# A change to a kernel

A Trainium2 kernel in Tile. Each change is traced through the code before it is run; then its result is given, and at the end why.

## The inputs

From the reference program:

~~~python
D_MODEL = 1024
BATCH = 1
SEQ = 256
DEPTH = 2
N_HEADS = 16
HEAD_DIM = D_MODEL // N_HEADS
CONV_WIDTH = 31
D_FF = ((8 * D_MODEL // 3) + 127) // 128 * 128
N_EXPERTS = 8
TOP_K = 2
Q_BLOCK = 128
EPS = 1e-6
N_A_LAYERS = (DEPTH + 1) // 2
N_B_LAYERS = DEPTH - N_A_LAYERS
N_DENSE = (DEPTH + 1) // 2
N_MOE = DEPTH // 2
FORGET_BIAS_MEAN = 2.0
DEPTH_2 = 1
HEAD_DIM_2 = 64
MIX_WIDTH = D_MODEL
ATT_HEADS = 8
GDN_HEADS = 8
ATT_WIDTH = ATT_HEADS * HEAD_DIM_2
GDN_WIDTH = GDN_HEADS * HEAD_DIM_2
MOBA_BLOCK = 256
MOBA_TOPK = 3
MOBA_QCHUNK = 32
GDN_CHUNK = 64
CONV_WIDTH_2 = 4
D_FF_2 = 4 * D_MODEL
REL_BUCKETS = 32
REL_MAX_EXACT = 16
REL_MAX_DIST = 128
IN_SIZES = [ATT_WIDTH, ATT_WIDTH, ATT_WIDTH, 3 * GDN_WIDTH, GDN_WIDTH, GDN_HEADS, GDN_HEADS]
IN_COLS = sum(IN_SIZES)
_drawn_inputs = setup_inputs
def setup_inputs(seed=0):
    out = dict(first_inputs(seed))
    for name, value in second_inputs(seed + 1).items():
        if name != "x":
            out[name + "_2"] = value
    return out
def setup_inputs(seed=0):
    import zlib
    import numpy as np
    out = dict(_drawn_inputs(seed))
    spreads = {}
    factors = {}
    for name, (base, spread) in spreads.items():
        noise = np.random.default_rng([zlib.crc32(name.encode()), seed]).standard_normal(out[name].shape)
        drawn = base * np.exp(spread * noise) if base else spread * noise
        out[name] = __import__('jax').numpy.asarray(drawn.astype(out[name].dtype))
    for name, factor in factors.items():
        out[name] = (out[name] * factor).astype(out[name].dtype)
    return out
~~~

## The kernel

This version passes the check below. Parts that the changes do not touch are left out, as marked.

~~~python
from contextlib import ExitStack
import concourse.bass as bass
import concourse.tile as tile
from concourse import mybir
from concourse._compat import with_exitstack
F32 = mybir.dt.float32
F32R = mybir.dt.float32r
I32 = mybir.dt.int32
AF = mybir.ActivationFunctionType
ALU = mybir.AluOpType
AX = mybir.AxisListType
P = 128
T = 256
D = 1024
KD = D // P
FF = 2816
FF2 = 4096
NE = 8
# ... lines 19 to 22 left out
SPAN = CW + 1 - 4 + T
# ... lines 24 to 27 left out
def _const_tables():
    import numpy as np
    p = np.arange(P)
    eye = np.eye(P, dtype=np.float32)
# ... lines 32 to 34 left out
    def put(name, a):
        nonlocal pos
        a = np.ascontiguousarray(a, dtype=np.float32).reshape(P, -1)
        cols[name] = (pos, pos + a.shape[1])
        parts.append(a)
        pos += a.shape[1]
    put("ident", eye)
    put("flip", eye[::-1])
# ... lines 43 to 46 left out
    put("causT", np.where(p[None, :] >= p[:, None], 0.0, NEG))
    put("iota", np.tile(1 + p[None, :], (P, 1)))
    ind = np.zeros((P, 8, 16))
    for b in range(8):
        ind[:64, b, 2 * b] = 1
        ind[64:, b, 2 * b + 1] = 1
    put("ind", ind)
    e = np.arange(NE)
    put("low", np.tile((e[None, :] < e[:, None]).reshape(1, 64), (P, 1)))
    put("qsc", np.where(p < 8, 0.125, 1.0)[:, None])
    put("eps", np.full((P, 1), EPS))
    nmain = pos
# ... lines 59 to 73 stand in the diff
    large = 16 + (np.log(np.maximum(dd, 1).astype(np.float32) / np.float32(16)) / np.float32(math.log(128 / 16))
                  * np.float32(16)).astype(np.int32)
    large = np.minimum(large, 31)
    bucket = np.where(dd < 16, dd, large)
    oh = np.zeros((32, 2, 384), np.float32)
    oh[:, 0] = (np.arange(32)[:, None] == bucket[None, :]) * (d >= 0)[None, :]
    oh[:8, 1] = np.where(d >= 0, 0.0, NEG)[None, :]
    sel = np.zeros((48, 8, P), np.float32)
    for b in range(8):
# ... lines 83 to 86 left out
    level = np.concatenate(lparts, axis=1)
    return main, cols, level, lv, oh.reshape(32, 768), sel.reshape(48, 8 * P)
_MAIN, _COLS, _LEVEL, _LV, _OH, _SEL = _const_tables()
@with_exitstack
def kernel_body(ctx: ExitStack, tc: tile.TileContext, ins: dict, out: bass.AP):
    nc = tc.nc
    pe, act, dve, pool = nc.tensor, nc.scalar, nc.vector, nc.gpsimd
    cpool = ctx.enter_context(tc.tile_pool(name="consts", bufs=1))
# ... lines 95 to 101 left out
    def nm(s):
        uid[0] += 1
        return f"{s}_{uid[0]}"
    def b4(s, dt=F32, cols=1024):
        return apool.tile([P, cols], dt, tag="b4", name=nm(s))
    def bank(s, tag="mm"):
        return psum.tile([P, 512], F32, tag=tag, name=nm(s))
    def wk(s, cols, dt=F32, rows=P):
        if cols <= 256:
            return kpool.tile([rows, cols], dt, tag="t1", name=nm(s), bufs=7)
        assert cols <= 518
        return kpool.tile([rows, cols], dt, tag="t2", name=nm(s), bufs=9)
    def sm(s, cols, rows=P, bufs=None):
        return spool.tile([rows, cols], F32, tag=s, name=nm(s), **({"bufs": bufs} if bufs else {}))
    def f(ap):
        return ap.bitcast(F32)
    def v3(t, n):
        return t.rearrange("p (a b) -> p a b", b=n)
    def mm(o, l, r, start, stop):
        pe.matmul(o, l, r, start=start, stop=stop, skip_group_check=True)
    def mm3(o, L, R, first, last):
        mm(o, L[0], R[0], first, False)
        mm(o, L[0], R[1], False, False)
        mm(o, L[1], R[0], False, last)
    def tt(o, a, b, op, eng=None):
        return (eng or dve).tensor_tensor(out=o, in0=a, in1=b, op=op)
    def stt(o, a, s, b, op0, op1, **kw):
        return dve.scalar_tensor_tensor(o, a, s, b, op0=op0, op1=op1, **kw)
# ... lines 130 to 133 left out
    def split(hi, lo, src, eng=None):
        act.activation(hi, src, AF.Copy)
        tt(lo, src, f(hi), ALU.subtract, eng)
# ... lines 137 to 140 left out
    for tb in range(2):
# ... lines 142 to 145 left out
    def C(name):
        a, b = _COLS[name]
        return cm[:, a:b]
    ident = C("ident")
# ... lines 150 to 162 left out
    def bc4(s, name):
        t = b4(s)
        late(lambda: bcast_load(t, ins["rows"][_ROWS.index(name):_ROWS.index(name) + 1, :], D))
        return t
# ... lines 167 to 177 left out
    def wraw(ap):
        raw = wpool.tile([P, 2048], F32, tag="raw", name=nm("raw"), bufs=RAW_BUFS)
        nc.sync.dma_start(raw, ap)
        return [raw[:, c:c + CV] for c in range(0, 2048, CV)]
# ... lines 182 to 186 left out
    def wload(ap, n, eng=None, raw=None, act_slots=False):
        raw = raw or wraw(ap)
        H, L = [], []
        for e, r in zip(eng if isinstance(eng, tuple) else (eng, eng), raw):
            if act_slots:
                hi, lo = b4("whi", F32R), b4("wlo", F32R)
            else:
                hi = wpool.tile([P, CV], F32R, tag="whi", name=nm("whi"), bufs=HL_BUFS)
                lo = wpool.tile([P, CV], F32R, tag="wlo", name=nm("wlo"), bufs=HL_BUFS)
            with ExitStack() as order:
                for i in hold:
                    order.enter_context(tc.issue_after(i))
                split(hi, lo, r, e)
            for j in range(0, CV, n):
                H.append(hi[:, j:j + n])
                L.append(lo[:, j:j + n])
        return H, L
    def wcols(w, c, eng=None):
        return wload(w[c], 256, eng)
    def wrows(w, c, eng=None):
        return wload(w[c], D, eng)
# ... lines 208 to 215 left out
        ps_ = [bank(tag)[:, :T] for _ in range(2)]
# ... lines 217 to 220 left out
    def lin_small(w, n, hT, R, scale=1.0):
# ... lines 222 to 226 left out
        ps_ = bank("psm")
# ... lines 228 to 233 left out
    def lin_tok(ps_, W, hT, n=256):
        for tb in range(2):
# ... lines 236 to 247 left out
    def new_acc():
        return [[bank("acc", "acc") for _ in range(2)] for _ in range(2)]
    def rsqrt_mean(ss, tb, scale=1.0 / D):
# ... lines 251 to 265 left out
    class Feed:
# ... lines 267 to 291 left out
        def take(self, key, make):
            w = self.pre.pop(key, make)
            return w() if callable(w) else w
# ... lines 295 to 322 left out
        def R(self, scale=1.0):
# ... lines 324 to 332 left out
        def R2(self, scale=1.0):
# ... lines 334 to 338 left out
        for tb in range(2):
# ... lines 340 to 349 left out
    def add_residual(acc, x, nxt):
        new = [b4("x") for _ in range(2)]
        def done(tb, nh):
# ... lines 353 to 357 left out
    def add_normed(acc, g, x, nxt):
        new = [b4("x") for _ in range(2)]
        mg = [b4("mg") for _ in range(2)]
        ss = [sm(f"pss{tb}", 2) for tb in range(2)]
        def done(tb, nh):
            c = slice(nh * 512, (nh + 1) * 512)
            square_sum(ss[tb][:, nh:nh + 1], acc[tb][nh])
            if nh == 0:
                ts(ss[tb][:, 0:1], ss[tb][:, 0:1], 1.0 / D, EPS, ALU.mult, ALU.add)
            else:
                sv, r = sm("psv", 1), sm(f"rstdp{tb}", 1)
                stt(sv, ss[tb][:, 1:2], 1.0 / D, ss[tb][:, 0:1], ALU.mult, ALU.add)
                pool.tensor_tensor(out=r, in0=sv, in1=mhalf, op=ALU.pow)
            tt(mg[tb][:, c], acc[tb][nh], g[:, c], ALU.mult)
            if nh == 0:
                return
            for h in range(2):
                c = slice(h * 512, (h + 1) * 512)
                stt(new[tb][:, c], mg[tb][:, c], r, x[tb][:, c], ALU.mult, ALU.add)
                if not nxt:
                    (nc.sync if h else nc.scalar).dma_start(out[tb * P:(tb + 1) * P, c], new[tb][:, c])
            if nxt and tb:
                for t in range(2):
                    for h in range(2):
                        nxt.piece(t, h, new[t])
        return new, done
    rsel = []
    def row_sel():
        if not rsel:
            rsel.append(cpool.tile([P, 16], F32R, name="rsel"))
            for r0 in range(0, P, 32):
                pool.tensor_copy(rsel[0][r0:r0 + 32], ident[0:32, 0:16])
        return rsel[0]
    def two_parts(src, n):
        t = wk("parts", T, F32R, rows=64)
        pool.tensor_copy(t[0:32], ident[0:32, P - 1:P].to_broadcast([32, T]))
        act.activation(t[0:n], src, AF.Copy)
        tt(t[32:32 + n], src, f(t[0:n]), ALU.subtract)
        return t[0:32 + n]
    def softplus_into(dst, y, n, rows=P):
        ab = sm("sp_a", n, rows, bufs=1)
        stt(ab, y, -1.0, y, ALU.mult, MX)
        e = sm("sp_e", n, rows, bufs=1)
        act.activation(e, ab, AF.Exp, scale=-1.0)
        z = sm("sp_z", n, rows, bufs=1)
        ts(z, e, 2.0, None, ALU.add)
# ... lines 404 to 409 left out
        for c in (15, 13, 11, 9, 7, 5, 3):
            stt(a, a, 1.0 / c, z2, ALU.add, ALU.mult)
        stt(a, a, 1.0, z, ALU.add, ALU.mult)
        m = sm("sp_m", n, rows, bufs=1)
        ts(m, y, 0.0, None, MX)
        stt(dst, a, 2.0, m, ALU.mult, ALU.add)
# ... lines 416 to 418 left out
    def mixer_consts(step):
        if step == 0:
            gfin[0] = bc4("gfin", "final_norm")
            ohn = mixc["ohn"] = apool.tile([32, 768], F32, tag="b4", name="ohn")
            late(lambda: pool.dma_start(ohn, ins["c_oh"]))
            mixc["rb"] = sm("rb", 8, 32, bufs=1)
            late(lambda: pool.dma_start(mixc["rb"], ins["rel_bias_2"]))
            mixc["lev"] = b4("lev")
            late(lambda: pool.dma_start(mixc["lev"][:, :_LEVEL.shape[1]], ins["c_level"]))
            mixc["hsel0"] = apool.tile([48, 8 * P], F32, tag="b4", name="hsel0")
            late(lambda: pool.dma_start(mixc["hsel0"], ins["c_sel"]))
        elif step == 1:
# ... lines 431 to 433 left out
            p1 = bank("rel")
            mm(p1[:8, :384], mixc["rb"], ohn[:, :384], True, True)
            r1 = wk("relrow", 384, rows=8)
            tt(r1, p1[:8, :384], ohn[:8, 384:768], ALU.add)
            scr = dpool.tile([8, 384], F32, name="relscr")
            pool.dma_start(scr, r1)
            sa = scr[:, :]
            mixc["tmp"] = [b4("reltmp") for _ in range(2)]
            for i in range(2):
                pool.dma_start(v3(mixc["tmp"][i], 256), bass.AP(tensor=sa.tensor, offset=sa.offset + i * 4 * 384,
                                                                ap=[[1, P], [384, 4], [1, 256]]))
        else:
            mixc["rel"] = [b4("relB") for _ in range(2)]
            for i in range(2):
                for c in range(2):
# ... lines 449 to 460 stand in the diff
            else:
                finish(acc, Wi, kt, False, done)
    dp = (dve, pool)
    W_IN_ENG = [dve] * 8
    CONV_DVE, CONV_PE = (0, 1, 2), (3, 4, 5, 6, 7)
    def conv_block(x, feed, nxt):
        hT = feed.views[0]
        w_in = ins["conv_w_in"]
        us = [b4("u", cols=2 * (CPAD + T)) for _ in range(4)]
# ... lines 470 to 474 left out
        co = [b4("co") for _ in range(2)]
# ... lines 476 to 478 left out
        nc.sync.dma_start(w4, ins["taps4"])
        eye = w4[:, 256:288][:, None, :].to_broadcast([P, 32, 32])
        def taps_dve(cb, j0=0, j1=CW):
            for j in range(j0, j1):
                if j:
                    stt(cv[cb], uv[cb][:, j + 1:j + 1 + T], dw(j, cb), cv[cb], ALU.mult, ALU.add)
                else:
                    ts(cv[cb], uv[cb][:, 1:1 + T], dw(0, cb), V("conv_b_dw", cb), ALU.mult, ALU.add)
        def shift(cb, scr):
            U = wpool.tile([P, 2048], F32, tag="raw", name=nm("ush"), bufs=RAW_BUFS)[:, :4 * SPAN]
            base = scr[:, cb % 2 * (CPAD + T):(cb % 2 + 1) * (CPAD + T)]
            row = 2 * (CPAD + T)
            for s_ in range(4):
                src = bass.AP(tensor=base.tensor, offset=base.offset + s_, ap=[[row, 32], [32 * row, 4], [1, SPAN]])
                pool.dma_start(v3(U[s_ * 32:(s_ + 1) * 32], SPAN), src)
            shifted[cb] = v3(U, SPAN)
        def taps_pe(cb):
# ... lines 496 to 500 left out
            act.activation(cv[cb], pc[:, :T], AF.Identity, bias=V("conv_b_dw", cb))
        for i in range(4):
            ps_ = [bank("pa"), bank("pg")]
            for j in range(2):
                lin_feat(ps_[j], feed.take(("in", 4 * j + i), lambda: wcols(w_in, 4 * j + i, W_IN_ENG[2 * i + j])), hT)
            for c in range(2):
                cb = 2 * i + c
                sg = kpool.tile([P, T], F32, tag="R", name=nm("sg"), bufs=2)
                sig = act.activation(sg, ps_[1][:, c * T:(c + 1) * T], AF.Sigmoid, bias=V("conv_b_in", 8 + cb))
                stt(uv[cb][:, CPAD:], ps_[0][:, c * T:(c + 1) * T], V("conv_b_in", cb), sg, ALU.add, ALU.mult)
            on_pe = [cb for cb in (2 * i, 2 * i + 1) if cb in CONV_PE]
            if on_pe:
                scr = dpool.tile([P, 2 * (CPAD + T)], F32, name=f"uscr{i}")
                pool.dma_start(scr, us[i])
                for cb in on_pe:
                    shift(cb, scr)
                    diag[cb] = b4("diag")
                    tt(v3(diag[cb], 32), eye, w4[:, cb * 32:(cb + 1) * 32][:, :, None].to_broadcast([P, 32, 32]), ALU.mult)
        hold[:] = [sig.ins]
# ... lines 520 to 526 left out
    def conv_tail(x, cv, co, s4, nxt):
# ... lines 528 to 541 left out
        pr = bank("plr")
        for tb in range(2):
# ... lines 544 to 554 left out
        for tb in range(2):
# ... lines 556 to 559 left out
        acc = new_acc()
        new, done = add_residual(acc, xb, nxt)
# ... lines 562 to 564 left out
    def ffn_block(x, feed, nxt):
        hT = feed.views[0]
        wg, wu, wd = ins["ffn_w_gate"], ins["ffn_w_up"], ins["ffn_w_down"]
        acc = new_acc()
        n = FF // 256
        new, done = add_residual(acc, x, nxt)
        pend = None
        def down(c, kt):
            W = wrows(wd, c)
# ... lines 574 to 579 left out
        for c in range(n):
# ... lines 581 to 593 left out
            pend = (c, [(hi[:, j * T:(j + 1) * T], lo[:, j * T:(j + 1) * T]) for j in range(2)])
        down(*pend)
        return new
    def att_scores(hp, qT, kT, add_bias, mask_of):
        res = []
        for j in range(2):
            h = 2 * hp + j
            s = slice(j * 64, (j + 1) * 64)
            ps_ = bank("sc")
            if add_bias:
                add_bias(ps_[:, 0:384], h)
            mm(ps_[:, 0:P], qT[s, 0:P], kT[s, 0:P], not add_bias, True)
            mm(ps_[:, P:P + T], qT[s, P:T], kT[s, :], not add_bias, True)
            sc = wk("sc", 384)
            mx = sm("mx", 2)
            m0, m1 = mask_of(h)
            dve.tensor_tensor_reduce(out=sc[:, 0:P], in0=ps_[:, 0:P], in1=m0, scale=1.0, scalar=-3.0e38,
                                     op0=ALU.add, op1=MX, accum_out=mx[:, 0:1])
            dve.tensor_tensor_reduce(out=sc[:, P:], in0=ps_[:, P:P + T], in1=m1, scale=1.0, scalar=-3.0e38,
                                     op0=ALU.add, op1=MX, accum_out=mx[:, 1:2])
            ts(mx, mx, -1.0, None, ALU.mult)
            se = sm("se", 2)
            act.activation(sc[:, 0:P], sc[:, 0:P], AF.Exp, bias=mx[:, 0:1], accum_out=se[:, 0:1])
            act.activation(sc[:, P:], sc[:, P:], AF.Exp, bias=mx[:, 1:2], accum_out=se[:, 1:2])
            dve.reciprocal(out=se, in_=se)
            ts(sc[:, 0:P], sc[:, 0:P], se[:, 0:1], None, ALU.mult)
            ts(sc[:, P:], sc[:, P:], se[:, 1:2], None, ALU.mult)
            res.append(sc)
        return res
    def att_values(hp, probs, vtok, ohi, olo):
        po = bank("po", "acc")
        pTs = []
        for j in range(2):
            pt = bank("pt")
            for i in range(3):
                pe.transpose(pt[:, i * P:(i + 1) * P], probs[j][:, i * P:(i + 1) * P], ident)
            pT = wk("pT", 384)
            act.activation(pT, pt[:, :384], AF.Copy)
            pTs.append(pT)
        for j in range(2):
            s = slice(j * 64, (j + 1) * 64)
            vc = slice((2 * hp + j) * 64, (2 * hp + j + 1) * 64)
            mm(po[s, 0:T], vtok[0][:, vc], pTs[j][:, 0:T], True, False)
            mm(po[s, P:T], vtok[1][:, vc], pTs[j][:, T:384], False, True)
        split(ohi, olo, po[:, :T])
    def forget_block(x, feed, nxt):
# ... lines 640 to 645 left out
        ohi, olo = hT_tiles("o")
        oT = hT_view(ohi, olo)
# ... lines 648 to 652 left out
        pend = {}
# ... lines 654 to 690 left out
        def v_chunk(i):
            ps_ = bank("pv")
            lin_tok(ps_, wcols(w_kvf, 4 + i), hkv)
            for tb in range(2):
                act.activation(vt[tb][:, i * 256:(i + 1) * 256], ps_[:, tb * 256:(tb + 1) * 256], AF.Copy,
                               scale=feed.rs[tb])
# ... lines 697 to 706 left out
        for step in "q0 s0 s1 q1 o0 v1 o1 s2 s3 k2 o2 q2 o3 v2 s4 s5 k3 o4 q3 o5 s6 s7 v3 o6 o7".split():
            {"k": k_chunk, "q": q_chunk, "v": v_chunk, "s": scores, "o": values}[step[0]](int(step[1]))
        acc = new_acc()
        new, done = add_residual(acc, x, nxt)
# ... lines 711 to 749 left out
    def moe_block(x, feed, nxt):
# ... lines 751 to 755 left out
        for tb in range(2):
# ... lines 757 to 763 left out
        g4, e4 = [t.rearrange("p (t a b) -> p t a b", t=2, a=NE) for t in (gt_, eq_)]
# ... lines 765 to 776 left out
        def one_hots(e):
            G = [wk("G", T, F32R) for _ in range(2)]
# ... lines 779 to 807 left out
        def scatter(acc, yhi, ylo, GT, gate, bk, after=None):
# ... lines 809 to 821 left out
        def overflow():
# ... lines 823 to 831 left out
            def run():
                most = nc.values_load(cint[0:1, 0:1], min_val=0, max_val=T, skip_runtime_bounds_check_because=
                                      "a count of at most 256 tokens, used in a comparison only")
                with tc.If(most > P):
# ... lines 836 to 842 left out
                    g2, xh, xl, wh, wl, mt = [b4("ov", F32R) for _ in range(6)]
                    wr, sg = b4("ovw"), b4("ovs")[:, 0:256]
                    pka = sm("pke", 4, bufs=1)
                    r2 = sm("rs2", 1, bufs=1)
                    p1, p2 = bank("ov"), bank("ov")
# ... lines 848 to 852 left out
                    with tc.For_i(0, NE) as ev:
# ... lines 854 to 858 left out
                        def half(w, c, h):
                            if w is moe_gu:
                                src = w[bass.ds(ev, 1)].rearrange("e c h p n -> (e c h) p n")[2 * c + h // 2]
                            else:
                                src = w[bass.ds(ev, 1)].rearrange("e c p n -> (e c) p n")[c]
# ... lines 864 to 918 left out
        pend = None
        start(0)
        for e in range(NE):
            for c in range(NCH):
                J = jobs[e]
                pgu = bank("pgu")
                for m in range(2):
                    W = feed.take((m, e, c), lambda: wload(moe_gu[e][c][m], 512))
                    for j in range(4):
                        k = 4 * m + j
                        mm3(pgu, (J["xg"][0][k], J["xg"][1][k]), (W[0][j], W[1][j]), k == 0, k == KD - 1)
                    if m == 0 and pend:
                        transposes(pend)
                sg = wk("msg", 256)
                gated(sg, pgu, J["r"])
                if pend:
                    down(pend)
                pend = dict(e=e, c=c, sg=sg)
                if (e, c) == (0, 0):
# ... lines 938 to 940 left out
                    for tb in range(2):
                        cc = slice(tb * NE, (tb + 1) * NE)
                        ts(nm1[:, tb:tb + 1], m8[:, tb * NE:tb * NE + 1], -1.0, None, ALU.mult)
                        act.activation(ex[:, cc], lg[:, cc], AF.Exp, bias=nm1[:, tb:tb + 1])
                        stt(gates[:, cc], ex[:, cc], 1.0, sel[:, cc], ALU.mult, ALU.mult, accum_out=den[:, tb:tb + 1])
# ... lines 946 to 955 left out
        transposes(pend)
        if nxt:
            nxt.load()
        down(pend)
        return x
    class FinalFeed(Feed):
# ... lines 962 to 967 left out
        def stat(self, tb, x):
# ... lines 969 to 976 left out
            r2 = rsqrt_mean(q, f"g{tb}")
            r = sm(f"rr{tb}", 1)
            tt(r, r1, r2, ALU.mult)
            self.xg[tb], self.r1[tb], self.rs[tb] = xg, r1, r
        def base(self):
            for tb in range(2):
                ts(self.xg[tb], self.xg[tb], self.r1[tb], None, ALU.mult)
            return self.xg
    def mixer_block(x, feed, nxt):
        hT = feed.views[0]
# ... lines 987 to 997 stand in the diff
        def gdn_chunk(i):
            ps_ = bank("pqkv")
            lin_feat(ps_, chunk(6 + i), hT)
            pad = wk("cpad", 2 * (T + 3))
            p3_ = pad.rearrange("p (c t) -> p c t", c=2)
            pool.memset(p3_[:, :, 0:3], 0.0)
            tt(p3_[:, :, 3:], v3(ps_, T), feed.R2(), ALU.mult)
            for c in range(2):
                cb = 2 * i + c
                o = qkv[i // 2][:, ((i % 2) * 2 + c) * T:((i % 2) * 2 + c + 1) * T]
                ts(o, p3_[:, c, 0:T], V("conv_w_2", cb), None, ALU.mult)
                for j in range(1, 4):
                    stt(o, p3_[:, c, j:j + T], V("conv_w_2", j * 12 + cb), o, ALU.mult, ALU.add)
            o = qkv[i // 2][:, (i % 2) * 512:(i % 2 + 1) * 512]
            act.activation(o, o, AF.Silu)
        def gate_chunk(i):
            ps_ = bank("pz")
            lin_feat(ps_, chunk(12 + i), hT)
            z = zs[:, i * 512:(i + 1) * 512]
            tt(v3(z, T), v3(ps_, T), feed.R2(), ALU.mult)
            act.activation(z, z, AF.Silu)
        def qk_chunk(m, i):
            ps_ = bank("paq")
            lin_feat(ps_, chunk(2 * m + i), hT)
            tt(v3((aq, ak)[m][:, i * 512:(i + 1) * 512], T), v3(ps_, T), feed.R2(1.0 if m else 0.125), ALU.mult)
        def v_chunk(i):
            ps_ = bank("pav")
            lin_tok(ps_, chunk(4 + i), hT)
# ... lines 1026 to 1034 stand in the diff
        for tb in range(2):
            pe.transpose(pab[:, tb * 16:(tb + 1) * 16], abT[:16, tb * P:(tb + 1) * P], ident[0:16, 0:16])
        ya = sm("ya", 16, bufs=1)
        beta = sm("beta", 16, bufs=1)
        pab3 = v3(pab[:, :32], 16)
        tt(v3(ya, 8), pab3[:, :, 0:8], dtb[:, None, :].to_broadcast([P, 2, 8]), ALU.add)
        act.activation(v3(beta, 8), pab3[:, :, 8:16], AF.Sigmoid)
        gg = sm("gg", 16, bufs=1)
        softplus_into(gg, ya, 16)
# ... lines 1044 to 1052 stand in the diff
        mm(pg[:, 16:24], C("ones"), gg[:, 0:8], True, True)
        mm(pg[:8, 256:384], gg[:, 0:8], C("tri"), True, True)
        mm(pg[:8, 384:512], gg[:, 8:16], C("tri"), True, True)
        ngc = sm("ngc", 16, bufs=1)
        ts(ngc, pg[:, 0:16], -1.0, None, ALU.mult)
# ... lines 1058 to 1071 stand in the diff
                b = i * 4 + c
                mm(pn[:16, :T], v3(C("ind"), 16)[:, b, :], sqs[i][:, c * T:(c + 1) * T], b == 0, b == 7)
        rn = wk("rn", T, rows=16)
        act.activation(rn, pn[:16, :T], AF.Sqrt, bias=C("eps")[:16])
# ... lines 1076 to 1082 stand in the diff
                for cc in range(2):
                    b = i * 4 + c + cc
# ... lines 1085 to 1220 stand in the diff
        for b in range(4):
            mm(pn2[:8, :T], v3(C("ind"), 16)[:, b, 0:8], osq[:, b * T:(b + 1) * T], b == 0, b == 3)
        rn2 = wk("rn2", T, rows=8)
        act.activation(rn2, pn2[:8, :T], AF.Sqrt, scale=1.0 / 64, bias=C("eps")[:8])
# ... lines 1225 to 1244 stand in the diff
        return bass.AP(tensor=a.tensor, offset=a.offset, ap=[a.ap[0], [2 * P, 2], [1, P]])
    def mlp_block(x, feed, nxt):
        hT = feed.views[0]
        gp = bc4("gpost", "post_mlp_norm_2")
        wu, wd = ins["w_up_2"], ins["w_down_2"]
        acc = new_acc()
        n = FF2 // 256
        new, done = add_normed(acc, gp, x, nxt)
        pend = None
        def down(c, kt):
            W = wrows(wd, c)
            if nxt and c == n - 1:
                nxt.load()
            if c < n - 1:
                lin_rows(acc, W, kt, c == 0)
            else:
                finish(acc, W, kt, False, done)
        for c in range(n):
            Wu = feed.take(("u", c), lambda: wcols(wu, c))
            rl = wk("fsg", 512)
            if c == 0:
                for nb, pu in enumerate(lin_first("pu", Wu, hT)):
                    stt(rl[:, nb * T:(nb + 1) * T], pu, 0.0, feed.R(), MX, ALU.mult)
            else:
                pu = bank("pu")
                lin_feat(pu, Wu, hT)
                stt(v3(rl, T), v3(pu, T), 0.0, feed.R2(), MX, ALU.mult)
            tt(rl, rl, rl, ALU.mult, pool)
            hi = wk("fhi", 512, F32R)
            lo = wk("flo", 512, F32R)
            split(hi, lo, rl)
            if pend:
                down(*pend)
            pend = (c, [(hi[:, j * T:(j + 1) * T], lo[:, j * T:(j + 1) * T]) for j in range(2)])
        down(*pend)
        return new
    def feed_of(st):
        fd = {"A": lambda: Feed(gain_of("mix_norm")), "B": lambda: Feed(gain_of("ffn_norm")),
              "C": lambda: Feed(gain_of("kv_norm"), gain_of("mix_norm", KD)), "D": RouteFeed,
              "F": FinalFeed, "G": lambda: Feed(gain_of("pre_mlp_norm_2"))}[st]()
        if st == "A":
            fd.early = {("in", 0): lambda: wcols(ins["conv_w_in"], 0)}
        elif st == "D":
            for i, (m, c) in enumerate(MOE_EARLY):
                ap, n = (moe_d[0][c], D) if m == 2 else (moe_gu[0][c][m], 512)
                key = ("d" if m == 2 else m, 0, c)
                if i < MOE_HL:
                    fd.early[key] = lambda ap=ap, n=n: wload(ap, n)
                else:
                    def later(ap=ap, n=n):
                        raw = wraw_act(ap)
                        return lambda: wload(None, n, None, raw)
# ... lines 1297 to 1304 stand in the diff
              ("G", mlp_block)]
    x, feed = xs, feed_of("A")
    feed.load()
    load_rest()
    feed.whole(x)
    for i, (st, fn) in enumerate(blocks):
        nxt = feed_of(blocks[i + 1][0]) if i + 1 < len(blocks) else None
        x = fn(x, feed, nxt)
        feed = nxt
# ... lines 1314 to 1321 left out
_ROWS = ["conv_b_out", "final_norm", "post_mix_norm_2", "post_mlp_norm_2"]
_SMALL = {"b_f": (0, 16), "router_b": (16, 8), "dt_bias_2": (24, 8), "A_log_2": (32, 8)}
def _lay_out(inputs):
# ... lines 1325 to 1331 left out
    def rows(w):
        lead, n = w.shape[:-2], w.shape[-2] // 256
        return np.moveaxis(w.reshape(lead + (n, 2, P, D)), -3, -2).reshape(lead + (n, P, 2048))
# ... lines 1335 to 1344 left out
    taps4 = np.concatenate([taps4.reshape(P, 256), np.tile(np.eye(32, dtype=np.float32), (4, 1))], axis=1)
    for n, k in _VECS:
        v = g[n].reshape(-1, P) if n != "gdn_norm_w_2" else np.tile(g[n].reshape(1, 64), (1, 2))
        assert v.shape[0] == k
        vec.append(v.T)
    r = np.stack([g[n].reshape(-1) for n in _ROWS])
    smalls = np.concatenate([g[n].reshape(1, -1) for n in _SMALL], axis=1)
    w_in_2 = g["w_in_2"][0]
    feeds = dict(
        x=g["x"][0], vecs=np.concatenate(vec, axis=1), rows=r, smalls=smalls, taps4=taps4, c_main=_MAIN, c_level=_LEVEL, c_oh=_OH, c_sel=_SEL,
        rel_bias_2=g["rel_bias_2"].T, router_w=thin(g["router_w"][0]), w_f=padded(g["w_kvf"][:, 2 * D:]),
        w_ab_2=padded(w_in_2[:, 3584:]), w_kvf=cols(g["w_kvf"][:, :2 * D]), w_in_2=cols(w_in_2[:, :3584]),
        conv_w_in=cols(g["conv_w_in"][0]), w_q=cols(g["w_q"][0]), ffn_w_gate=cols(g["ffn_w_gate"][0]),
        ffn_w_up=cols(g["ffn_w_up"][0]), w_up_2=cols(g["w_up_2"][0]), moe_w_gu=pairs(g["moe_w_gate"][0], g["moe_w_up"][0]),
        conv_w_out=rows(g["conv_w_out"][0]), w_o=rows(g["w_o"][0]),
        ffn_w_down=rows(g["ffn_w_down"][0]), moe_w_down=rows(g["moe_w_down"][0]), w_out_2=rows(g["w_out_2"][0]),
        w_down_2=rows(g["w_down_2"][0]))
    return {k: np.ascontiguousarray(v) for k, v in feeds.items()}
_OUT = ((T, D), "float32")
# ... lines 1364 to 1379 left out
~~~

## The check

Each version is built for the chip and then run in the instruction-level simulator with its race detector on. The run must end, and the outputs must be finite and agree with the reference within bounds. A version can fail by a data race, a semaphore race, a deadlock, NaN or inf, wrong values, a read of memory that it has not written, or a refusal by the build. The simulator fills memory that was never written with NaN and refuses most reads of bytes that still belong to an earlier tile. Tile gives a tile its slot at its first write; tiles of one tag take their slots in the order in which the code first writes them, while other ready work may be reordered; a deadlock over slots is found when the kernel is built.

## Change 1, to the kernel above

~~~diff
--- before.py
+++ after.py
@@ -59,15 +59,12 @@
     lv = {}
     lpos = 0
     lparts = []
-    for s in (1, 2, 4, 8, 16, 32, 64):
-        m = ((p[:, None] // (2 * s)) == (p[None, :] // (2 * s))) & ((p[:, None] // s) % 2 == 0) & (
-            (p[None, :] // s) % 2 == 1)
-        for nm, a in ((("m", s), m), (("mT", s), m.T)):
-            if nm[0] == "m" and s > 1:
-                continue
-            lv[nm] = (lpos, lpos + P)
-            lparts.append(a.astype(np.float32))
-            lpos += P
+    rw, cl = (p % 64)[:, None], np.arange(64)[None, :]
+    for key, a in [("eye", rw == cl)] + [(s, (rw // (2 * s) == cl // (2 * s)) & ((cl // s) % 2 == 0) & ((rw // s) % 2 == 1))
+                                         for s in (1, 2, 4, 8, 16, 32)]:
+        lv[key] = (lpos, lpos + 64)
+        lparts.append(a.astype(np.float32))
+        lpos += 64
     d = 255 - np.arange(384)
     dd = np.maximum(d, 0)
     import math
@@ -449,12 +446,12 @@
                     p2 = bank("rel")
                     mm(p2, C("flip"), mixc["tmp"][i][:, c * 512:(c + 1) * 512], True, True)
                     act.activation(mixc["rel"][i][:, c * 512:(c + 1) * 512], p2, AF.Copy)
-    def rows_all(acc, W, hT, done, nxt, ahead=()):
+    def rows_all(acc, W, hT, done, nxt, ahead=(), begin=0):
         ahead = list(ahead)
-        for i in range(4):
+        for i in range(begin, 4):
             kt = [(hT[0][2 * i + j], hT[1][2 * i + j]) for j in range(2)]
             Wi = ahead.pop(0) if ahead else W(i)
-            if nxt and i == (0 if nxt.soon else 3):
+            if nxt and i == (begin if nxt.soon else 3):
                 nxt.load()
             if i < 3:
                 lin_rows(acc, Wi, kt, i == 0)
@@ -987,11 +984,11 @@
         x = feed.base()
         w = ins["w_in_2"]
         relB, lev, hsel = mixc["rel"], mixc["lev"], mixc["hsel"]
-        def LV(*key):
+        def LV(key, n):
             a, b = _LV[key]
-            return lev[:, a:b]
+            return lev[:, None, a:b].to_broadcast([P, n, 64])
         def chunk(i):
-            return feed.take(("w", i), lambda: wcols(w, i, (dve, pool)))
+            return feed.take(("w", i), lambda: wcols(w, i, dve))
         qkv = [b4("qkv") for _ in range(3)]
         zs = b4("zs")
         aq, ak, av = b4("aq"), b4("ak"), b4("av")
@@ -1026,9 +1023,21 @@
             for tb in range(2):
                 act.activation(av[:, tb * 512 + i * 256:tb * 512 + (i + 1) * 256], ps_[:, tb * 256:(tb + 1) * 256], AF.Copy,
                                scale=feed.rs[tb])
-        gdn_chunk(2)
+        ohi, olo = [b4("ohi", F32R)], [b4("olo", F32R)]
+        def mask_of(h):
+            t = relB[h // 4][:, (h % 4) * T:(h % 4 + 1) * T]
+            return t[:, P:T], t
+        pend = []
+        def att_step(hp):
+            if hp < 4:
+                pend.append((hp, att_scores(hp, aq[:, hp * T:(hp + 1) * T], ak[:, hp * T:(hp + 1) * T], None, mask_of)))
+            if hp > 0:
+                h_, pr = pend.pop(0)
+                o = slice(h_ * T, (h_ + 1) * T)
+                att_values(h_, pr, [av[:, 0:512], av[:, 512:1024]], ohi[0][:, o], olo[0][:, o])
+        qk_chunk(0, 0)
         abT = lin_small(ins["w_ab_2"], 16, hT, feed.R)
-        qk_chunk(0, 0)
+        qk_chunk(1, 0)
         dtb = bc_small("dt_bias_2")
         alog = bc_small("A_log_2")
         pab = bank("pab")
@@ -1044,9 +1053,8 @@
         ea = sm("ea", NH2, bufs=1)
         act.activation(ea, alog, AF.Exp)
         stt(v3(gg, 8), v3(gg, 8), -1.0, ea[:, None, :].to_broadcast([P, 2, 8]), ALU.mult, ALU.mult)
-        gdn_chunk(3)
-        qk_chunk(1, 0)
-        gdn_chunk(0)
+        gdn_chunk(2)
+        v_chunk(0)
         pg = bank("pgc")
         for tb in range(2):
             mm(pg[:, tb * 8:(tb + 1) * 8], C("tri"), gg[:, tb * 8:(tb + 1) * 8], True, True)
@@ -1058,14 +1066,20 @@
         rem = sm("rem", 8, bufs=1)
         tt(rem, pg[:, 16:24], ngc[:, 0:8], ALU.add)
         gcT = two_parts(pg[:8, 256:512], 8)
-        v_chunk(0)
+        att_step(0)
+        gdn_chunk(3)
+        att_step(1)
+        qk_chunk(0, 1)
+        gdn_chunk(0)
+        qk_chunk(1, 1)
+        att_step(2)
         gdn_chunk(1)
-        gate_chunk(0)
-        gdn_chunk(4)
+        v_chunk(1)
+        att_step(3)
         sqs = [b4("gsq") for _ in range(2)]
         for i in range(2):
             act.activation(sqs[i], qkv[i], AF.Square)
-        gdn_chunk(5)
+        gdn_chunk(4)
         pn = bank("pn")
         for i in range(2):
             for c in range(4):
@@ -1076,7 +1090,8 @@
         dve.reciprocal(out=rn, in_=rn)
         ts(rn, rn, C("qsc")[:16], None, ALU.mult)
         rn = two_parts(rn, 16)
-        gate_chunk(1)
+        gdn_chunk(5)
+        att_step(4)
         for i in range(2):
             for c in range(0, 4, 2):
                 ps_ = bank("pbc")
@@ -1085,136 +1100,188 @@
                     mm(ps_[:, cc * T:(cc + 1) * T], hsel[0:48, b * P:(b + 1) * P], rn, True, True)
                 tt(qkv[i][:, c * T:(c + 2) * T], qkv[i][:, c * T:(c + 2) * T], ps_, ALU.mult)
         qk = qkv
-        ohi, olo = [b4("ohi", F32R)], [b4("olo", F32R)]
-        def mask_of(h):
-            t = relB[h // 4][:, (h % 4) * T:(h % 4 + 1) * T]
-            return t[:, P:T], t
-        pend = []
-        def att_step(hp):
-            if hp < 4:
-                pend.append((hp, att_scores(hp, aq[:, hp * T:(hp + 1) * T], ak[:, hp * T:(hp + 1) * T], None, mask_of)))
-            if hp > 0:
-                h_, pr = pend.pop(0)
-                o = slice(h_ * T, (h_ + 1) * T)
-                att_values(h_, pr, [av[:, 0:512], av[:, 512:1024]], ohi[0][:, o], olo[0][:, o])
-        NT = [b4("NT") for _ in range(3)]
-        AT = [b4("AT") for _ in range(3)]
-        def gdn_scores(h):
-            s = slice((h % 2) * 64, (h % 2 + 1) * 64)
-            hc = slice(h * P, (h + 1) * P)
-            c0 = (h // 2) * T
-            qTh = qk[0][s, c0:c0 + T]
-            kTh = qk[1][s, c0:c0 + T]
+        N0 = [b4("N0") for _ in range(4)]
+        N2 = [b4("N2") for _ in range(2)]
+        def part(h, w):
+            if w < 4:
+                o = h % 2 * 512 + w * P
+                return N0[h // 2][:, o:o + P]
+            o = h % 4 * 256 + (w - 4) * P
+            return N2[h // 4][:, o:o + P]
+        def diagonal(b, h):
+            return part(h, 4 * b)
+        def gdn_scores(hp):
+            c0 = hp * T
             pb = bank("pdec")
-            mm(pb[:, :T], row_sel()[0:40, h:h + 1].to_broadcast([40, P]), gcT, True, True)
-            dc = wk("dc", 384)
-            tt(bass_pair(dc), v3(pb[:, :T], P), C("causT")[:, None, :].to_broadcast([P, 2, P]), ALU.add)
-            act.activation(dc[:, 0:P], dc[:, 0:P], AF.Exp, bias=ngc[:, h:h + 1])
-            act.activation(dc[:, P:T], pb[:, P:T], AF.Exp, bias=rem[:, h:h + 1])
-            act.activation(dc[:, T:384], dc[:, T:384], AF.Exp, bias=ngc[:, 8 + h:9 + h])
-            p1, p2 = bank("ps1"), bank("ps2")
-            mm(p1[:, 0:T], kTh[:, 0:P], kTh, True, True)
-            mm(p1[:, T:512], kTh[:, 0:P], qTh, True, True)
-            mm(p2[:, 0:P], kTh[:, P:T], kTh[:, P:T], True, True)
-            mm(p2[:, P:T], kTh[:, P:T], qTh[:, P:T], True, True)
-            for tl, o1, o2 in ((NT, 0, 0), (AT, T, P)):
-                for part in range(2):
-                    stt(tl[part][:, hc], p1[:, o1 + part * P:o1 + (part + 1) * P], beta[:, h:h + 1],
-                        dc[:, part * P:(part + 1) * P], ALU.mult, ALU.mult)
-                stt(tl[2][:, hc], p2[:, o2:o2 + P], beta[:, 8 + h:9 + h], dc[:, T:384], ALU.mult, ALU.mult)
+            p1, p2 = [bank("ps1") for _ in range(2)], [bank("ps2", "acc") for _ in range(2)]
+            for j in range(2):
+                h = 2 * hp + j
+                mm(pb[:, j * T:(j + 1) * T], row_sel()[0:40, h:h + 1].to_broadcast([40, P]), gcT, True, True)
+            kq = [[t[j * 64:(j + 1) * 64, c0:c0 + T] for t in (qk[1], qk[0])] for j in range(2)]
+            for w in range(2):
+                for j in range(2):
+                    mm(p1[j][:, w * T:(w + 1) * T], kq[j][0][:, 0:P], kq[j][w], True, True)
+            for w in range(2):
+                for j in range(2):
+                    mm(p2[j][:, w * P:(w + 1) * P], kq[j][0][:, P:T], kq[j][w][:, P:T], True, True)
+            for j in range(2):
+                h = 2 * hp + j
+                pj = pb[:, j * T:(j + 1) * T]
+                dc = wk("dc", 384)
+                tt(bass_pair(dc), v3(pj, P), C("causT")[:, None, :].to_broadcast([P, 2, P]), ALU.add)
+                act.activation(dc[:, 0:P], dc[:, 0:P], AF.Exp, bias=ngc[:, h:h + 1])
+                act.activation(dc[:, P:T], pj[:, P:T], AF.Exp, bias=rem[:, h:h + 1])
+                act.activation(dc[:, T:384], dc[:, T:384], AF.Exp, bias=ngc[:, 8 + h:9 + h])
+                o = h % 2 * 512
+                stt(v3(N0[h // 2][:, o:o + 512], T), v3(p1[j], T), beta[:, h:h + 1], dc[:, None, 0:T].to_broadcast([P, 2, T]),
+                    ALU.mult, ALU.mult)
+                o = h % 4 * 256
+                stt(v3(N2[h // 4][:, o:o + 256], P), v3(p2[j][:, :T], P), beta[:, 8 + h:9 + h],
+                    dc[:, None, T:384].to_broadcast([P, 2, P]), ALU.mult, ALU.mult)
+        W, V_, WX = b4("Wi"), b4("Vi"), b4("Wx")
+        groups = [(b, g) for g in range(2) for b in range(2)]
+        halves = [slice(0, 64), slice(64, P)]
+        def cols_of(b, g):
+            o = (b * 8 + g * 4) * 64
+            return slice(o, o + 256)
+        def flip_blocks(ps_, src):
+            for i in range(4):
+                for d in halves:
+                    mm(ps_[d, i * 64:(i + 1) * 64], src(i)[d], ident[d, d], True, True)
+        def first_level(g):
+            for b in range(2):
+                cs = cols_of(b, g)
+                pt_ = bank("pi")
+                for i in range(4):
+                    for d in halves:
+                        mm(pt_[d, i * 64:(i + 1) * 64], diagonal(b, g * 4 + i)[d, d], ident[d, d], True, True)
+                tt(v3(V_[:, cs], 64), v3(pt_[:, :256], 64), LV(1, 4), ALU.mult)
+                tt(v3(V_[:, cs], 64), LV("eye", 4), v3(V_[:, cs], 64), ALU.subtract)
+            to_w(g)
+        def to_w(g, last=False):
+            for b in range(2):
+                cs = cols_of(b, g)
+                pt_ = bank("pi")
+                flip_blocks(pt_, lambda i: V_[:, cs.start + i * 64:cs.start + (i + 1) * 64])
+                if last:
+                    act.activation(W[:64, cs], pt_[:64, :256], AF.Copy)
+                    act.activation(WX[64:, cs], pt_[64:, :256], AF.Copy)
+                else:
+                    act.activation(W[:, cs], pt_[:, :256], AF.Copy)
+        def level(g, s_):
+            Ys = []
+            for b in range(2):
+                cs = cols_of(b, g)
+                py = bank("pi")
+                for i in range(4):
+                    c = slice(cs.start + i * 64, cs.start + (i + 1) * 64)
+                    for d in halves:
+                        mm(py[d, i * 64:(i + 1) * 64], diagonal(b, g * 4 + i)[d, d], V_[d, c], True, True)
+                Y = wk("Y", 256)
+                tt(v3(Y, 64), v3(py[:, :256], 64), LV(s_, 4), ALU.mult)
+                Ys.append(Y)
+            for b, Y in zip(range(2), Ys):
+                cs = cols_of(b, g)
+                pz_ = bank("pi")
+                for i in range(4):
+                    c = slice(cs.start + i * 64, cs.start + (i + 1) * 64)
+                    for d in halves:
+                        mm(pz_[d, i * 64:(i + 1) * 64], W[d, c], Y[d, i * 64:(i + 1) * 64], True, True)
+                tt(V_[:, cs], V_[:, cs], pz_[:, :256], ALU.subtract)
+            to_w(g, s_ == 32)
+        def couple(g):
+            Ys = []
+            for b in range(2):
+                cs = cols_of(b, g)
+                py = bank("pi")
+                for i in range(4):
+                    c = slice(cs.start + i * 64, cs.start + (i + 1) * 64)
+                    mm(py[64:, i * 64:(i + 1) * 64], diagonal(b, g * 4 + i)[0:64, 64:], V_[0:64, c], True, True)
+                Y = wk("Y", 256)
+                act.activation(Y[64:], py[64:, :256], AF.Copy)
+                Ys.append(Y)
+            for b, Y in zip(range(2), Ys):
+                cs = cols_of(b, g)
+                pz_ = bank("pi")
+                for i in range(4):
+                    c = slice(cs.start + i * 64, cs.start + (i + 1) * 64)
+                    mm(pz_[:64, i * 64:(i + 1) * 64], Y[64:, i * 64:(i + 1) * 64], WX[64:, c], True, True)
+                act.activation(WX[:64, cs], pz_[:64, :256], AF.Copy, scale=-1.0)
+        gv = b4("gv")
         def v_tokens():
             for tb in range(2):
                 ps_ = bank("pvt")
                 for c in range(4):
                     pe.transpose(ps_[:, c * P:(c + 1) * P], qkv[2][:, c * T + tb * P:c * T + (tb + 1) * P], ident)
                 act.activation(gv[:, tb * 512:(tb + 1) * 512], ps_, AF.Copy)
-        Wt = [b4("Wi") for _ in range(2)]
-        Vt = [b4("Vi") for _ in range(2)]
-        groups = [(b, slice(g * 512, (g + 1) * 512)) for g in range(2) for b in range(2)]
-        idb = ident[:, None, :].to_broadcast([P, 4, P])
-        def mask4(*key):
-            return LV(*key)[:, None, :].to_broadcast([P, 4, P])
-        def blk4(ps_, lhs, rhs):
-            for i in range(4):
-                c = slice(i * P, (i + 1) * P)
-                mm(ps_[:, c], lhs[:, c], rhs[:, c], True, True)
-        def first_level(g):
-            for b in range(2):
-                cs = slice(g * 512, (g + 1) * 512)
-                N = NT[2 * b][:, cs]
-                pt_ = bank("pi", "acc")
-                for i in range(4):
-                    c = slice(i * P, (i + 1) * P)
-                    pe.transpose(pt_[:, c], N[:, c], ident)
-                tt(v3(Vt[b][:, cs], P), v3(pt_, P), mask4("mT", 1), ALU.mult)
-                tt(v3(Vt[b][:, cs], P), idb, v3(Vt[b][:, cs], P), ALU.subtract)
-                tt(v3(Wt[b][:, cs], P), v3(N, P), mask4("m", 1), ALU.mult, pool)
-                tt(v3(Wt[b][:, cs], P), idb, v3(Wt[b][:, cs], P), ALU.subtract, pool)
-        gv = b4("gv")
-        for step in "q1 g0 a0 k1 a1 g1 v1 t0 g2 a2 g3 g4 b0 a3 g5 a4 g6 g7 b1".split():
-            {"a": att_step, "g": gdn_scores, "q": lambda i: qk_chunk(0, i), "k": lambda i: qk_chunk(1, i), "v": v_chunk,
-             "t": lambda i: v_tokens(), "b": first_level}[step[0]](int(step[1]))
-        raws = [wraw(ins["w_out_2"][i]) for i in range(4)]
-        ahead = [wload(None, D, pool, raws.pop(0)) for i in range(2)]
-        for s_ in (2, 4, 8, 16, 32):
-            Ys = []
-            for b, cs in groups:
-                py = bank("pi", "acc")
-                blk4(py, NT[2 * b][:, cs], Vt[b][:, cs])
-                Y = wk("Y", 512)
-                tt(v3(Y, P), v3(py, P), mask4("mT", s_), ALU.mult)
-                Ys.append(Y)
-            for (b, cs), Y in zip(groups, Ys):
-                pz_ = bank("pi", "acc")
-                blk4(pz_, Wt[b][:, cs], Y)
-                tt(Vt[b][:, cs], Vt[b][:, cs], pz_, ALU.subtract)
-            for b, cs in groups:
-                pt_ = bank("pi", "acc")
-                for i in range(4):
-                    c = slice(cs.start + i * P, cs.start + (i + 1) * P)
-                    pe.transpose(pt_[:, i * P:(i + 1) * P], Vt[b][:, c], ident)
-                act.activation(Wt[b][:, cs], pt_, AF.Copy)
-        Ys = []
-        for b, cs in groups:
-            py = bank("pi", "acc")
-            N4, V4 = v3(NT[2 * b][:, cs], P), v3(Vt[b][:, cs], P)
-            for i in range(4):
-                mm(py[64:, i * 64:(i + 1) * 64], N4[:, i, 64:], V4[:, i, :64], True, True)
-            Y = wk("Y", 256)
-            act.activation(Y[64:], py[64:, :256], AF.Copy)
-            Ys.append(Y)
-        for (b, cs), Y in zip(groups, Ys):
-            pz_ = bank("pi", "acc")
-            W4 = v3(Wt[b][:, cs], P)
-            for i in range(4):
-                mm(pz_[:64, i * 64:(i + 1) * 64], Y[64:, i * 64:(i + 1) * 64], W4[64:, i, 64:], True, True)
-            act.activation(W4[:64, :, 64:], v3(pz_[:64, :256], 64), AF.Copy, scale=-1.0)
-        def apply(Wb, rhs):
+        gdn_scores(0)
+        gate_chunk(0)
+        gdn_scores(1)
+        first_level(0)
+        gate_chunk(1)
+        gdn_scores(2)
+        level(0, 2)
+        gdn_scores(3)
+        first_level(1)
+        level(0, 4)
+        level(1, 2)
+        v_tokens()
+        gp = bc4("gpost", "post_mix_norm_2")
+        acc = new_acc()
+        new, done = add_normed(acc, gp, x, nxt)
+        oh = [v3(ohi[0], T)[:, k, :] for k in range(4)]
+        ol = [v3(olo[0], T)[:, k, :] for k in range(4)]
+        w_out = [wrows(ins["w_out_2"], i, dve) for i in range(2)]
+        def out_rows(i, tb):
+            s = slice(tb * P, (tb + 1) * P)
+            for j in range(2):
+                k = 2 * i + j
+                for nh in range(2):
+                    c = slice(nh * 512, (nh + 1) * 512)
+                    mm3(acc[tb][nh], (oh[k][:, s], ol[k][:, s]), (w_out[i][0][j][:, c], w_out[i][1][j][:, c]), k == 0, False)
+        level(0, 8)
+        out_rows(0, 0)
+        level(1, 4)
+        level(0, 16)
+        out_rows(0, 1)
+        level(1, 8)
+        level(0, 32)
+        out_rows(1, 0)
+        level(1, 16)
+        couple(0)
+        level(1, 32)
+        couple(1)
+        def apply(b, rhs):
             ps_ = bank("pu")
             for h in range(NH2):
-                mm(ps_[:, h * 64:(h + 1) * 64], Wb[:, h * P:(h + 1) * P], rhs[:, h * 64:(h + 1) * 64], True, True)
+                o = slice(h * 64, (h + 1) * 64)
+                c = slice((b * 8 + h) * 64, (b * 8 + h + 1) * 64)
+                mm(ps_[0:64, o], W[0:64, c], rhs[0:64, o], True, True)
+                mm(ps_[64:, o], WX[:, c], rhs[:, o], True, True)
             u = wk("gu", 512)
             act.activation(u, ps_, AF.Copy)
             return u
-        u1 = apply(Wt[0], gv[:, 0:512])
+        u1 = apply(0, gv[:, 0:512])
         ps_ = bank("pm21")
         for h in range(NH2):
-            mm(ps_[:, h * 64:(h + 1) * 64], NT[1][:, h * P:(h + 1) * P], u1[:, h * 64:(h + 1) * 64], True, True)
+            mm(ps_[:, h * 64:(h + 1) * 64], part(h, 1), u1[:, h * 64:(h + 1) * 64], True, True)
+        out_rows(1, 1)
         r2 = wk("gu", 512)
         tt(r2, gv[:, 512:1024], ps_, ALU.subtract)
-        u2 = apply(Wt[1], r2)
+        u2 = apply(1, r2)
         og = b4("og")
         osq = b4("osq")
         for b in range(4):
-            po = bank("pog", "acc")
-            for j in range(2):
-                h = 2 * b + j
-                s = slice(j * 64, (j + 1) * 64)
-                hc = slice(h * P, (h + 1) * P)
-                uc = slice(h * 64, (h + 1) * 64)
-                mm(po[s, 0:P], u1[:, uc], AT[0][:, hc], True, True)
-                mm(po[s, P:T], u1[:, uc], AT[1][:, hc], True, False)
-                mm(po[s, P:T], u2[:, uc], AT[2][:, hc], False, True)
+            po = bank("pog")
+            for w in range(3):
+                for j in range(2):
+                    h = 2 * b + j
+                    s = slice(j * 64, (j + 1) * 64)
+                    uc = slice(h * 64, (h + 1) * 64)
+                    if w < 2:
+                        mm(po[s, w * P:(w + 1) * P], u1[:, uc], part(h, 2 + w), True, w == 0)
+                    else:
+                        mm(po[s, P:T], u2[:, uc], part(h, 5), False, True)
             act.activation(osq[:, b * T:(b + 1) * T], po[:, :T], AF.Square)
             dve.tensor_copy(og[:, b * T:(b + 1) * T], po[:, :T])
         pn2 = bank("pn2")
@@ -1225,20 +1292,17 @@
         dve.reciprocal(out=rn2, in_=rn2)
         rn2 = two_parts(rn2, 8)
         nwc = V("gdn_norm_w_2", 0)
+        ohi.append(b4("ohi", F32R))
+        olo.append(b4("olo", F32R))
         for b in range(4):
             pb = bank("pob")
             mm(pb[:, :T], hsel[0:40, b * P:(b + 1) * P], rn2, True, True)
             c = slice(b * T, (b + 1) * T)
             stt(og[:, c], og[:, c], nwc, pb[:, :T], ALU.mult, ALU.mult)
             tt(og[:, c], og[:, c], zs[:, c], ALU.mult)
-        ohi.append(b4("ohi", F32R))
-        olo.append(b4("olo", F32R))
-        split(ohi[1], olo[1], og)
+            split(ohi[1][:, c], olo[1][:, c], og[:, c])
         oT = hT_view(ohi, olo)
-        gp = bc4("gpost", "post_mix_norm_2")
-        acc = new_acc()
-        new, done = add_normed(acc, gp, x, nxt)
-        rows_all(acc, lambda i: wload(None, D, None, raws.pop(0)) if raws else wrows(ins["w_out_2"], i), oT, done, nxt, ahead)
+        rows_all(acc, lambda i: wrows(ins["w_out_2"], i, dve), oT, done, nxt, begin=2)
         return new
     def bass_pair(dc):
         a = dc[:, 0:P]
@@ -1297,8 +1361,8 @@
                     fd.early[key] = later
         else:
             for key, w, c in {"B": (("g", "ffn_w_gate", 0), ("u", "ffn_w_up", 0)), "C": (("k", "w_kvf", 0),),
-                              "F": (("w", "w_in_2", 8),), "G": (("u", "w_up_2", 0),)}[st]:
-                fd.early[key, c] = lambda w=w, c=c: wload(ins[w][c], 256, (dve, pool) if st == "F" else None, None, fd.soon)
+                              "F": (("w", "w_in_2", 0),), "G": (("u", "w_up_2", 0),)}[st]:
+                fd.early[key, c] = lambda w=w, c=c: wload(ins[w][c], 256, None, None, fd.soon)
         fd.soon = st == "G"
         return fd
     blocks = [("A", conv_block), ("B", ffn_block), ("C", forget_block), ("D", moe_block), ("F", mixer_block),
~~~

### Trace

1. Hunks in order.
- Level masks become 64 columns wide: keys "eye", 1 to 32, 448 columns.
- `rows_all` gains `begin`.
- `LV(key, n)` broadcasts to [P, n, 64]; `chunk` splits on `dve`.
- `ohi`, `olo` and `att_step` move up; the chunk order changes.
- `gdn_scores` works per head pair: `pb` and `p1` on tag "mm", `p2` on "acc". `N0` (4) and `N2` (2) replace `NT` and `AT` (6).
- The inverse is kept as 64-wide blocks in `W`, `V_`, `WX`; matmuls with `ident[d, d]` replace the transposes; all "pi" banks move to "mm".
- `acc`, `gp`, `new` and `mg` are created earlier; `out_rows` accumulates k = 0..3.
- `apply` becomes two matmuls per head; the `po` loop runs w outer, j inner, on tag "mm".
- `split` runs per column block; `rows_all(..., begin=2)`.
- The early chunk of "F" becomes ("w", 0).

2. Are moved reads written first? `att_step(0)` reads `aq[:, 0:256]` and `ak`, written by `qk_chunk(0, 0)` and `qk_chunk(1, 0)` (columns 0:512). `att_step(1)` runs values for hp 0, with vc in 0:128, after `v_chunk(0)`. `att_step(2)` scores columns 512:768 after both `qk_chunk(·, 1)`, and its values for hp 1 use columns 128:256. `att_step(3)` runs values for hp 2 (256:384) after `v_chunk(1)`. `sqs` reads `qkv[0]` and `qkv[1]` after gdn chunks 2, 3, 0, 1. `v_tokens` follows chunks 4 and 5. The first chunk taken is `chunk(0)`, which matches the early key. All are covered.

3. Layout of `part`. `p1[j]` holds k0·k in 0:256 and k0·q in 256:512. So w = 0..3 are old `NT[0]`, `NT[1]`, `AT[0]`, `AT[1]`. `N2` holds k1·k1 and k1·q1, so w = 4 is `NT[2]` and w = 5 is `AT[2]`. `diagonal(1, h)` is `part(h, 4)`. For h = 7, `part(7, 5)` is `N2[1][:, 896:1024]`, the last columns in range. Each `stt` has one PSUM input.

4. Masks. The old "mT" mask has an odd row block and an even column block inside one 2s block. The new mask states the same on `p % 64` and the column. For s ≤ 32 a 2s block lies inside a 64 block, so the compact form equals the old one. `first_level` computes `diagonal[d, d].T`, masks it and subtracts from "eye". `to_w` transposes the result, which gives I − N∘m as before. `level` computes N^T V, masks it, then W^T Y: the old recursion, half by half.

5. Row tiles in one bank? In `flip_blocks`, d = 0:64 has operands and output at partitions 0:64, and d = 64:128 has both at 64:128. These are different row tiles, but they write quadrants 0-1 and 2-3. The Trainium skill, PSUM — Partial Sum Buffer, records the measured collision for one bank and quadrant. It also quotes the vendor against two row tiles in one bank at all. Whether the checker tracks by bank or by quadrant is not printed, so this stays a possible race. In `gdn_scores` the row tiles j = 0 and j = 1 write `p1[0]`, `p1[1]` and `p2[0]`, `p2[1]`, separate live tiles. In `couple` each bank receives one row tile only.

6. `couple` and `apply`. The last `to_w` writes `W[:64]` (block 00) and `WX[64:]` (block 11). `couple` reads `V_[0:64]`, `Y[64:]` and `WX[64:]`, and writes `WX[:64]` = −W01. The old contraction over 128 rows added N11 times V[64:, :64], which was zero before coupling, so dropping it keeps the value. `apply` computes out[0:64] = W00^T rhs[0:64] and out[64:] = `WX`^T rhs. Column c = (b*8+h)*64 agrees with `cols_of` for h = 4g+i. `couple(0)` follows `level(0, 32)` and `couple(1)` follows `level(1, 32)`. Every matmul here has start and stop set, so cleared bits are harmless.

7. The `po` loop: does a start wipe a partial sum? The same PSUM page states that a start clears the written-bits of the bank on the quadrants written, and that a later matmul without start adds where the bit is set. For j = 0 (quadrants 0-1): w = 0 starts and writes 0:128. w = 1 starts, clears the bits, keeps the data of 0:128 and sets the bits of 128:256. w = 2 adds onto 128:256. The interleaved j = 1 matmuls touch quadrants 2-3 only. The sum is right.

8. The `acc` group. `out_rows(0, tb)` has k = 0, 1 with start at k == 0, and `out_rows(1, tb)` has k = 2, 3. All four calls are issued, in order per tb. `rows_all` from i = 2 has `i == 0` false and accumulates k = 4, 5, then finishes with 6, 7. `ohi[0]` is complete after `att_step(4)`. `nxt.soon` holds for "G", so `nxt.load()` runs at i = 2.

9. "acc" slots. `new_acc` needs four live tiles. `p2` takes two per pair, released by the `stt` into `N2`. The last, `gdn_scores(3)`, precedes the first write of `acc`. No "acc" bank is requested until the last `done` in `rows_all`, because "pi" and "pog" moved. No cycle here.

10. "mm" slots. In the code `gdn_scores` writes `pb`, `p1[0]` and `p1[1]` before their readers, three live. With eight banks and four for "acc", at most four remain; the count is left out. `att_values` and `moe` overflow show only two. The reader of `pb` needs no later "mm" write: `dc` for both j comes from `pb` alone. Two slots would still serve `pb` and `p1[0]` at w = 0 but make `p1[1]` wait for the readers of `pb`. Three suffice. Held alone across other calls are `pab`, `pg`, `pn` and the pm21 bank, as before; `out_rows(1, 1)` needs none.

11. Weight slots. `w_out` holds four hi and four lo tiles (2048 / CV per load, two loads). The old `ahead` held the same number. After `w_out` no weight load is written until `rows_all`, which follows `out_rows(1, 1)`. `gate_chunk(1)` comes earlier, so its slots are free. `HL_BUFS` is left out.

12. "t1" and "t2". `Y` is now in "t1" (7 slots), two live, beside `gcT` and `rn`. "t2" (9): `pend` holds two `sc` across gdn chunks; `att_step` peaks at four `sc` and two `pT`, plus `cpad`. Within bounds.

13. "b4" slots. The pool size is left out. At the old peak: x 2, `zs`, `lev`, `hsel`, `ohi`/`olo` 2, `NT`/`AT` 6, `Wt`/`Vt` 4, `gv`, `qkv` 3, `aq`, `ak`, `av`, `relB` 2. Now attention finishes before `N0` is written, which frees five tiles, and the inverse takes three instead of four. `gp` adds one. Slots come at first write, so `new` and `mg` cost nothing early. During attention: `ohi`/`olo` 2 and `sqs` 2 join, while `zs`, `N0` and `N2` are unwritten. The peak falls.

14. Weighing. Values, first writes and PSUM bits close. No fault is certain. The riskiest access is the pair of row tiles in one "pi" bank, closed by `ps_[d, ...]` placing them on disjoint quadrants. The second risk is the unseen "mm" count. A pass is forecast, with a bank-conflict race as the leading alternative.

Verdict before the run: it passes the check (chance of passing: 62 in 100).

### Result

The version passed the check. It also gave the right result on a Trainium2 chip.

## Why change 1 passed

A near version failed with a data race:

~~~text
PsumBankConflict: PSUM bank conflict (core 0): PE WRITE(pu_2991_15048) and the earlier PE WRITE(pu_2991_15048) both use PSUM bank 7, partitions 64-95, and nothing orders them: the earlier instruction is PE instruction #7932 and engine PE is only synchronized with PE instructions through #7919. PSUM collision: two Tensor Engine matmuls from different row tiles (stationary operands at SBUF partitions 64 and 0, tiling mode 64x64) write the same PSUM bank quadrant (partitions 64-127 and 64-127) without ordering. The PE array runs different row tiles of one tiling mode concurrently; on trn2 this is NRT error 1004 (PSUM_COLLISION) at 4 or more fp32 columns per matmul and silently wrong sums at 1-2 [cut]
~~~

From that version to this one:

~~~diff
--- before.py
+++ after.py
@@ -1159,10 +1159,14 @@
                 tt(v3(V_[:, cs], 64), LV("eye", 4), v3(V_[:, cs], 64), ALU.subtract)
             to_w(g)
-        def to_w(g):
+        def to_w(g, last=False):
             for b in range(2):
                 cs = cols_of(b, g)
                 pt_ = bank("pi")
                 flip_blocks(pt_, lambda i: V_[:, cs.start + i * 64:cs.start + (i + 1) * 64])
-                act.activation(W[:, cs], pt_[:, :256], AF.Copy)
+                if last:
+                    act.activation(W[:64, cs], pt_[:64, :256], AF.Copy)
+                    act.activation(WX[64:, cs], pt_[64:, :256], AF.Copy)
+                else:
+                    act.activation(W[:, cs], pt_[:, :256], AF.Copy)
         def level(g, s_):
             Ys = []
@@ -1185,5 +1189,5 @@
                         mm(pz_[d, i * 64:(i + 1) * 64], W[d, c], Y[d, i * 64:(i + 1) * 64], True, True)
                 tt(V_[:, cs], V_[:, cs], pz_[:, :256], ALU.subtract)
-            to_w(g)
+            to_w(g, s_ == 32)
         def couple(g):
             Ys = []
@@ -1202,5 +1206,5 @@
                 for i in range(4):
                     c = slice(cs.start + i * 64, cs.start + (i + 1) * 64)
-                    mm(pz_[:64, i * 64:(i + 1) * 64], Y[64:, i * 64:(i + 1) * 64], W[64:, c], True, True)
+                    mm(pz_[:64, i * 64:(i + 1) * 64], Y[64:, i * 64:(i + 1) * 64], WX[64:, c], True, True)
                 act.activation(WX[:64, cs], pz_[:64, :256], AF.Copy, scale=-1.0)
         gv = b4("gv")
@@ -1254,6 +1258,5 @@
                 c = slice((b * 8 + h) * 64, (b * 8 + h + 1) * 64)
                 mm(ps_[0:64, o], W[0:64, c], rhs[0:64, o], True, True)
-                mm(ps_[64:, o], W[64:, c], rhs[64:, o], True, False)
-                mm(ps_[64:, o], WX[0:64, c], rhs[0:64, o], False, True)
+                mm(ps_[64:, o], WX[:, c], rhs[:, o], True, True)
             u = wk("gu", 512)
             act.activation(u, ps_, AF.Copy)
~~~

The place most open to a fault is `apply`, where several matmuls write one `bank("pu")`. The rule comes from the message: two matmuls from different row tiles of one tiling mode must not write the same bank quadrant without ordering. The Trainium skill, PSUM — Partial Sum Buffer, records the same collision as measured on trn2.

The near version formed the lower half with two matmuls into `ps_[64:, o]`, one with stationary `W[64:, c]` and one with `WX[0:64, c]`. The message names that pair: stationary operands at partitions 64 and 0, tiling mode 64x64, outputs 64-127 and 64-127, tile `pu_2991_15048`.

This version has a single writer of those partitions per head, `mm(ps_[64:, o], WX[:, c], rhs[:, o], True, True)`, which contracts over all 128 rows. The other matmul writes `ps_[0:64, o]`, in other quadrants. The merge needs both blocks in one tile. The last `to_w` copies `pt_[64:, :256]` into `WX[64:, cs]`, and `couple` reads it there and writes `WX[:64, cs]`.

The `ps_[d, ...]` pairs in the "pi" banks also use two row tiles, but on partitions 0:64 and 64:128. The skill page quotes the vendor against two row tiles in one bank at all, which is stricter than the message. The check passed and the chip run gave the right result. The near version on a chip: not run.

The trace in hindsight. The row-tile question was never put to `apply`; step 6 checked only its values and start flags, and step 14 named the "pi" banks as riskiest. Step 5 had the right rule, by quadrant; the pass settles its doubt for the checker.

Step 5: "In `couple` each bank receives one row tile only" holds. Step 10: "Held alone across other calls are `pab`, `pg`, `pn` and the pm21 bank" is false for `pab` and `pg`, whose readers follow with no other bank call between; `pn` is likewise read at once. Of these only the pm21 bank is held, across `out_rows(1, 1)`, and that is new in this change, not "as before". Step 6: "writes `WX[:64]` = −W01" has the sign wrong; the copy with `scale=-1.0` stores the negated product, which is W01 itself, the value that the old code wrote into `W4[:64, :, 64:]`. Step 12 counts `rn` beside `Y`, but the last reader of `rn` is the "pbc" loop, which comes before the first `Y`. Step 13's old peak counts two tiles too many: in the old order `qkv[2]` is last read at step `t0` and `relB[0]` at step `a1`, before `b0` first writes `Wt` and `Vt`, so only two `qkv` tiles and one `relB` tile stand beside those four.

Steps 10, 11 and 13 rested on left-out slot counts; the build shows they suffice.

To carry over. When a change splits a 128-row matmul into 64-row pieces, list for every PSUM tile the start partition of each stationary operand and the output partitions; two different row tiles of one tiling mode must not write the same quadrant of one bank unordered, accumulating pairs included.
